# A change to a kernel

A Trainium2 kernel in raw Bass. Each change is traced through the code before it is run; then its result is given, and at the end why.

## The inputs

From the reference program:

~~~python
D_MODEL = 1024
BATCH = 1
SEQ = 512
DEPTH = 1
GRID_W = 64
CTX_LEN = 256
RET_HEADS = 8
RET_QK_DIM = 64
RET_V_DIM = 128
RET_QK_WIDTH = RET_HEADS * RET_QK_DIM
RET_V_WIDTH = RET_HEADS * RET_V_DIM
CHUNK = 128
ROPE_BASE = 10000.0
FOURIER_GROUPS = 4
FOURIER_GROUP_DIM = 128
FOURIER_WIDTH = FOURIER_GROUPS * FOURIER_GROUP_DIM
Q_OFF = 0
K_OFF = Q_OFF + RET_QK_WIDTH
V_OFF = K_OFF + RET_QK_WIDTH
G_OFF = V_OFF + RET_V_WIDTH
F_OFF = G_OFF + RET_V_WIDTH
IN_COLS = F_OFF + FOURIER_WIDTH
N_BRANCHES = 2
FFN_DIM = 2816
CONV_W = 3
N_MOD = 6
EPS = 1e-6
A_GROUPS = 8
A_WIDTH = 1024
A_GROUP_DIM = A_WIDTH // A_GROUPS
N_HEADS = 16
N_KV_HEADS = 4
HEAD_DIM = 64
B_WIDTH = N_HEADS * HEAD_DIM
KV_WIDTH = N_KV_HEADS * HEAD_DIM
WINDOW = 128
BLOCK = 128
N_EXPERTS = 16
CAPACITY_FACTOR = 2
D_EXPERT = 2048
OFF_U = 0
OFF_VA = OFF_U + A_WIDTH
OFF_Q = OFF_VA + A_WIDTH
OFF_K = OFF_Q + B_WIDTH
OFF_VB = OFF_K + KV_WIDTH
OFF_GATE = OFF_VB + KV_WIDTH
_drawn_inputs = setup_inputs
def setup_inputs(seed=0):
    out = dict(first_inputs(seed))
    for name, value in second_inputs(seed + 1).items():
        if name != "x":
            out[name + "_2"] = value
    return out
def setup_inputs(seed=0):
    import zlib
    import numpy as np
    out = dict(_drawn_inputs(seed))
    spreads = {}
    factors = {'b_mod': 4.787,
     'norm1_w': 4.223,
     'b_branch_gate': 8.0,
     'norm2_w': 3.28,
     'conv_b': 8.0,
     'ctx_2': 8.0,
     'c_ctx_2': 6.144,
     'b_ada_2': 5.752,
     'norm1_g_2': 8.0,
     'b_merge_gate_2': 8.0,
     'gmlp_ln_g_2': 8.0,
     'gmlp_ln_b_2': 8.0,
     'b_spatial_2': 8.0,
     'attn_sink_2': 8.0,
     'w_proj_b_2': 3.289,
     'norm2_g_2': 8.0}
    for name, (base, spread) in spreads.items():
        noise = np.random.default_rng([zlib.crc32(name.encode()), seed]).standard_normal(out[name].shape)
        drawn = base * np.exp(spread * noise) if base else spread * noise
        out[name] = __import__('jax').numpy.asarray(drawn.astype(out[name].dtype))
    for name, factor in factors.items():
        out[name] = (out[name] * factor).astype(out[name].dtype)
    return out
~~~

## The kernel

This version passes the check below. Parts that the changes do not touch are left out, as marked.

~~~python
from contextlib import ExitStack
import numpy as np
import concourse.bass as bass
from concourse import mybir
F32 = mybir.dt.float32
F32R = mybir.dt.float32r
ALU = mybir.AluOpType
ACT = mybir.ActivationFunctionType
AX = mybir.AxisListType
P = 128
D = 1024
KT = D // P
L = 512
TT = L // P
LC = 256
CT = LC // P
SLOTS = 6
RAW = 3
HIGH = 3
ESLOTS = 8
SLOT = 4096
# ... lines 22 to 60 left out
class Banks:
    def __init__(self):
        self.tiles, self.where, self.units = [], {}, []
    def add(self, name, by, width=1):
        if width == 2 and len(self.units) % 2:
            self.units.append(None)
        i = len(self.tiles)
        assert name not in self.where, name
        nth = sum(1 for t in self.tiles if t[1] == by) + 1
        self.tiles.append((name, by, len(self.units), nth, width))
        self.where[name] = i
        self.units += [i] * width
    def bank(self, name):
        return self.tiles[self.where[name]][2] % 8
    def before(self, name):
        _, _, u, _, w = self.tiles[self.where[name]]
        need = {}
        for v in range(u, u + w):
            for back in range(v - 8, -1, -8):
                if self.units[back] is not None:
                    _, by, _, nth, _ = self.tiles[self.units[back]]
                    need[by] = max(need.get(by, 0), nth)
                    break
# ... lines 84 to 91 stand in the diff
        b.add((tag, "wide"), "D")
    def mod_step(tag, c):
        if c:
            b.add((tag, "T", c - 1), "D")
        if c < PE_MODS:
            b.add((tag, c), "A")
    def merge(tag):
        for i, (kind, part, nq) in enumerate(MERGE):
            for n in range(4):
# ... lines 101 to 120 stand in the diff
        for t in range(TT):
            b.add(("v", hh, t), "D")
            if (hh, t) == (1, 1):
# ... lines 124 to 172 left out
    for hh in range(2):
# ... lines 174 to 198 left out
        for hh in range(2):
# ... lines 200 to 206 left out
def build_two_blocks(nc, x, c, ctx, c_ctx, w_mod, b_mod, norm1_w, w_in, ret_decay_f, ret_decay_b,
# ... lines 208 to 215 left out
    with es:
# ... lines 217 to 222 left out
        slots, slots_r = zip(*(two_types(f"weights{i}", SLOT) for i in range(SLOTS)))
        hT, hT_r = two_types("hT", KT, L)
        arena, arena_r = two_types("arena", AW)
        xT = sb("xT", KT, L)
        cst = sb("cst", NCONST)
        mean_ones = sb("mean_ones", P + 1)
        cols = sb("cols", 4, P)
        mod_cols, mod_cols2 = sb("mod_cols", 48, 2), sb("mod_cols2", 48, 2)
        scale_a = sb("scale_a", 3, KT)
# ... lines 232 to 250 left out
        def slot(i, k):
            return slots[i % SLOTS][:, :].rearrange("p (k n) -> p k n", k=k)
        names = """landed0 landed1 landed2 landed3 landed4 landed5 landed6 landed7 chunk_free tile_full freed_a freed_d consts_in
            vecs_in conv_in bcast_in dve_chain pool_chain ones_ready silu_ready mods_ready high_ready low_ready
            loads_turn merged_high merged_low branch_high branch_low act_high act_low h_plain
            h_rounded h4_ready sq_ready sum_ready quarter_high final_ready root_ready ctx_squared x_squared g_quarter recip_ready scaled h_ready rope_cos rope_in q_ready kw_ready
            decay_ready qdec_ready dist_in table_in table_arg table_exp table_ready o_square g_ready
            merged_ready conv_mid gelu_ready act_ready ln_ready ln_stats ln_root ya_ready exp_done
# ... lines 259 to 265 stand in the diff
        def tile(name):
            w = banks.tiles[banks.where[name]][4]
            k = banks.bank(name)
            return ps[:, k * 512:k * 512 + 512 * w]
# ... lines 270 to 278 left out
        def wait_full(eng, name):
            eng.wait_ge(S["tile_full"], banks.where[name] + 1)
            return tile(name)
        evacuated = {"A": 0, "D": 0}
        def free(name, by, last):
            _, b, _, nth, _ = banks.tiles[banks.where[name]]
            evacuated[by] += 1
            assert b == by and nth == evacuated[by], name
            if last is None:
                nc.vector.sem_inc(FREED[by], 1)
            else:
                last.then_inc(FREED[by], 1)
        def wait_freed(eng, name):
            _, by, _, nth, _ = banks.tiles[banks.where[name]]
            eng.wait_ge(FREED[by], nth)
# ... lines 294 to 296 left out
        chunk_at = {}
# ... lines 298 to 300 left out
        early = {"x": (3, x[0].rearrange("(t p) d -> p t d", p=P)),
                 ("mod1", 2): (5, kmaj(w_mod[0], 1024, 1536)),
                 "ctx": (4, ctx[0].rearrange("(t p) d -> p t d", p=P))}
        def mod1(i):
            chunk(("mod1", i), kmaj(w_mod[0], 512 * i, 512 * i + 512))
        def in1(i):
# ... lines 307 to 314 stand in the diff
        in1(6)
        mod1(5)
        for i, (kind, part, nq) in enumerate(MERGE):
# ... lines 318 to 322 left out
        def mod2(i):
# ... lines 324 to 348 left out
        order = {n: name for name, n in chunk_at.items()}
# ... lines 350 to 357 left out
        def landed(eng, name):
            if name in early:
                eng.wait_ge(S[f"landed{early[name][0]}"], 16)
                return early[name][0]
            n = chunk_at[name]
            if on_gpsimd_queue(name):
                loads = sum(on_gpsimd_queue(order[m]) for m in range(n % RAW, n + 1, RAW))
                eng.wait_ge(S[f"mod_landed{n % RAW}"], 16 * loads)
                return n % RAW
            loads = sum(queued_parts(m) for m in range(n % RAW, n + 1, RAW))
            eng.wait_ge(S[f"landed{n % RAW}"], 16 * loads)
            return n % RAW
# ... lines 370 to 373 left out
        def high_slot(i):
            return HIGH + i % 2
        def next_splits(issued, name):
            n = chunk_at[name]
            ahead = [i for i, m in enumerate(split) if m > n][:1]
            upto = ahead[0] + 1 if ahead and split[ahead[0]] <= n + 2 else len([m for m in split if m <= n])
            todo = range(issued[0], upto)
# ... lines 381 to 387 stand in the diff
                     ("in2", 6): ("vc2", 1)}
        for i in range(12):
            last_tile["mod1", i], last_tile["mod2", i] = ("mod1", i), ("mod2", i)
# ... lines 391 to 397 left out
            last_tile["up", j] = ("up", j, 3)
        def summed_mods(tag, c):
            return c - PE_MODS + 1 + (12 - PE_MODS if tag == "mod2" else 0)
        def wait_spent(sp, n):
            if order[n][0] in ("mod1", "mod2") and order[n][1] >= PE_MODS:
                sp.wait_ge(S["mod_summed"], summed_mods(*order[n]))
            elif order[n] in last_tile:
                sp.wait_ge(S["tile_full"], banks.where[last_tile[order[n]]] + 1)
            else:
                sp.wait_ge(S["chunk_free"], order[n][1] + 1)
# ... lines 408 to 420 left out
        TOKEN_ROOTS = {"n1": 1, "nc": 2, "nc2": 3}
        ctx_sums = small[:, 56:58]
        unused = at(0, TT, D)
        def squares(m, k):
            return at(4096 + 512 * k, L) if norm_tags[m] == "nf1" else sq8[:, k, :]
# ... lines 426 to 432 stand in the diff
        def m_sb(tag, c):
            return m_sbs[2 if tag == "mod2" else 1 if c >= 4 else 0][:, c % 2, :]
        h_high = slots_r[SLOTS - 1][:, :].rearrange("p (k n) -> p k n", k=KT)
        h_low = hT_r
        h_parts = (lambda k, a, b: h_high[:, k, a:b], lambda k, a, b: h_low[:, k, a:b])
        hc = at(10240, KT, LC)
        hc_highs = [at(0, 4, LC, rounded=True), at(9216, 4, LC, rounded=True)]
        hc_low = at(10240, KT, LC, rounded=True)
        hc_parts = (lambda k, a, b: hc_highs[k // 4][:, k % 4, a:b], lambda k, a, b: hc_low[:, k, a:b])
        obuf = at(0, 10, L)
        v1 = at(5120, TT, D)
        rope_cs = at(5120, 2, L)
        raw = at(6144, 2, L)
        rcos = at(7168, 2, L)
        rsin = at(8192, 2, L)
        kc = at(12288, CT, 512)
# ... lines 449 to 546 left out
        def _(sp):
            sp.dma_start(cst[:, :], consts).then_inc(S["consts_in"], 16)
            def early_load(name):
                i, src = early[name]
                k, w = src.shape[1], src.shape[2]
                sp.dma_start(slots[i][:, 0:k * w].rearrange("p (k n) -> p k n", k=k), src).then_inc(S[f"landed{i}"], 16)
            early_load("x")
            for n in range(NCH):
                if on_scalar_queue(order[n]) or on_gpsimd_queue(order[n]):
                    continue
                if n >= RAW:
# ... lines 558 to 564 stand in the diff
                        sp.dma_start(slots[sl][:, o:o + k * w].rearrange("p (k n) -> p k n", k=k),
                                     part).then_inc(S[f"landed{sl}"], 16)
                        o += k * w
                else:
# ... lines 569 to 577 stand in the diff
                    sp.dma_start(small[:, 24:40], attn_sink_2[0].partition_broadcast(P)).then_inc(S["bcast_in"], 16)
            def load(it, m):
                e, step = 2 * it + m % 2, m // 2 % STEPS
# ... lines 581 to 585 left out
                sp.dma_start(eslots[m % ESLOTS][:, :], src).then_inc(S[f"landed{m % ESLOTS}"], 16)
            sp.wait_ge(S["tile_full"], banks.where["m2", "proj", "b", 1, 3] + 1)
            load(0, SLOTS)
            for n in range(NCH - RAW, NCH):
                wait_spent(sp, n)
                load(0, n % RAW)
            for i in sorted(range(len(split) - 2, len(split)), key=high_slot):
                wait_spent(sp, split[i])
# ... lines 594 to 596 left out
            for j in range(STEPS):
                for r in range(2):
                    if r == 0:
                        sp.wait_ge(S["half_free"], 2 * j + 2)
                    else:
                        sp.wait_ge(S["chunk_free"], LOOP_FREE + 2 * j + 2)
                    for e in range(2):
                        src = w_exp_up_2[0, e, 256 * j:256 * j + 256, :].rearrange("(p r) n -> p r n", r=2)
                        sp.dma_start(eslots[2 * j + e][:, r * DE:(r + 1) * DE], src[:, r, :]).then_inc(
                            S[f"landed{2 * j + e}"], 16)
            for it in range(PAIRS):
                for m in range(2 * ESLOTS if it == 0 else 0, PAIR_CHUNKS - ESLOTS * (it == PAIRS - 1)):
                    sp.wait_ge(S["chunk_free"], LOOP_FREE + it * PAIR_CHUNKS + m - ESLOTS + 1)
                    load(it, m)
            for j in range(STEPS):
                sp.wait_ge(S["chunk_free"], LOOP_FREE + PAIRS * PAIR_CHUNKS - 2 * ESLOTS + 2 * j + 2)
                n = 4 if j == STEPS - 1 else 2
                for i in range(n):
                    for e in range(2):
                        sl, w = 2 * j + e, SLOT // n
# ... lines 617 to 619 left out
                        sp.dma_start(eslots[sl][:, i * w:(i + 1) * w], src[:, i * w:(i + 1) * w]).then_inc(done, 16)
            for t in range(TT - 1):
                sp.wait_ge(S["out_ready"], 2 * t + 2)
                sp.dma_start(out[0, t * P:(t + 1) * P, :], out_sb[:, t, :]).then_inc(S["stored"], 16)
            for hh in range(2):
                sp.wait_ge(S["out_ready"], 2 * TT - 1 + hh)
                sp.dma_start(out[0, L - P:L, hh * 512:(hh + 1) * 512],
                             out_sb[:, TT - 1, hh * 512:(hh + 1) * 512]).then_inc(S["stored"], 16)
            sp.wait_ge(S["stored"], 16 * (TT + 1))
        @block.tensor
        def _(pe):
# ... lines 631 to 637 stand in the diff
                return (slots[landed(pe, cname)][:, 0:kt * 512].rearrange("p (k n) -> p k n", k=kt),)
            def product(t, w, x, k, kt, w_range, x_range, w_first, kw=None):
                pairs = [(0, 0), (0, 1), (1, 0)] if len(w) == 2 else [(0, 0)]
                for n, (i, j) in enumerate(pairs):
# ... lines 642 to 645 left out
            def feature_tiles(cname, tnames, src, kt=KT, width=512, c0=0, between=None):
                w = parts_of(cname, kt)
                for n, tn in enumerate(tnames):
                    t = claim(pe, tn)[:, 0:width]
                    for k in range(kt):
                        last = product(t, w, src, k, kt, (c0 + n * P, c0 + n * P + P), (0, width), True)
                        if between and k == kt // 2:
                            between()
                    fill(tn, last)
            def first_tiles(cname, tnames, x, sem, ready, kt=KT, between=None):
                w = parts_of(cname, kt)
                ts = [claim(pe, tn) for tn in tnames]
                for k in range(kt):
                    pe.wait_ge(S[sem], ready + k + 1)
                    for n, t in enumerate(ts):
                        last = product(t, w, x, k, kt, (n * P, n * P + P), (0, L), True)
                        if k == kt - 1:
# ... lines 663 to 668 stand in the diff
                    o = claim(pe, tn)[:, 0:width]
                    for k in range(KT):
                        last = product(o, w, src, k, KT, (c0, c0 + width), (t * P, t * P + P), False)
                    fill(tn, last)
            def turn(name, parts):
                t = claim(pe, name)
                for o, src in parts:
                    rows = src.shape[0]
                    last = pe.transpose(t[:, o:o + rows], src, ident[0:rows, 0:rows])
                fill(name, last)
# ... lines 679 to 696 left out
            def spread(m, tag, width):
                pe.wait_ge(S["recip_ready"], m + 1)
                t = claim(pe, (tag, "wide"))
                for j in range(width // P):
                    last = pe.matmul(t[:, j * P:(j + 1) * P], recip[:, j:j + 1].broadcast_to([P, P]), ident,
                                     start=True, stop=True)
                fill((tag, "wide"), last)
            def mod_turn(tag, c):
                if c >= PE_MODS:
                    pe.wait_ge(S["mod_summed"], summed_mods(tag, c))
                    t = claim(pe, (tag, "T", c))
                    for j in range(4):
                        last = pe.matmul(t[:, j:j + 1], m_sb(tag, c)[:, j * P:(j + 1) * P], const("one"),
                                         start=True, stop=True)
                    fill((tag, "T", c), last)
                    return
                wait_freed(pe, (tag, c))
                t = claim(pe, (tag, "T", c))
                for j in range(4):
                    last = pe.matmul(t[:, 2 * j:2 * j + 2], m_sb(tag, c)[:, j * P:(j + 1) * P],
# ... lines 717 to 729 stand in the diff
                fill((tag, c), last)
            def merge(tag):
                ready = 0 if tag == "m1" else FG + KT
                for i, (kind, part, nq) in enumerate(MERGE):
# ... lines 734 to 737 left out
                    else:
                        p = "ab".index(part)
                        high, low = (h_high, h_low)[p], branch_lows[tag][p]
                        x = (lambda k, a, b, v=high: v[:, k, a:b], lambda k, a, b, v=low: v[:, k, a:b])
                        kt = branches[tag][p][1]
# ... lines 743 to 766 left out
            def out_proj(tag, mtag, m, norm_tag):
# ... lines 768 to 774 left out
                for n in range(4, KT):
                    feature_tiles((tag, 1), [(tag, n)], x, c0=n % 4 * P,
                                  between=(lambda: route_step(6)) if (tag, n) == ("out2", 7) else None)
                    if tag == "out1" and n == 6:
                        mod_turn("mod1", 11)
                    for k in {4: (0, 1, 2, 3), 5: (4,), 6: (5,), 7: ()}[n]:
# ... lines 781 to 808 stand in the diff
                t = claim(pe, "S").rearrange("p (d j e) -> p d j e", d=2, j=4)
                for d in range(2):
                    for h in range(H1):
                        o = 64 * (h % 2)
                        for tt in range(CT):
# ... lines 814 to 851 left out
            pe.wait_ge(S["q_ready"], 8)
# ... lines 853 to 871 left out
            for g in range(FG):
                for m in range(2):
                    t = claim(pe, ("fa", g, m))
                    for k, c0, n in FA_PARTS:
                        pe.wait_ge(S["f_ready"], 1 if k >= 2 else 2)
# ... lines 877 to 890 left out
            for j in range(UPN):
                if j == 0:
                    first_tiles(("up", 0), [("up", 0, n) for n in range(4)], h_parts, "h_ready", 2 * KT,
                                between=lambda: mod_step("mod2", 0))
                else:
                    feature_tiles(("up", j), [("up", j, n) for n in range(4)], h_parts)
# ... lines 897 to 899 left out
            for j in range(6):
                kt = 4 if j < 5 else 2
# ... lines 902 to 1078 left out
            def expert_chunk(it, m, rows):
                sl = m % ESLOTS
# ... lines 1081 to 1164 left out
            for it in range(PAIRS):
# ... lines 1166 to 1175 left out
                if it == PAIRS - 1:
                    pe.wait_ge(S["rows_kept"], 4)
# ... lines 1178 to 1221 left out
        def _(act_e):
            A = act_e.activation
            def copy_out(name, dst, func=ACT.Copy, width=512, **kw_):
                t = wait_full(act_e, name)[:, 0:width]
                free(name, "A", A(dst, t, func, **kw_))
# ... lines 1227 to 1242 left out
            def norm_root(m, tag, width, bias=eps_col):
                act_e.wait_ge(S["recip_ready"], m)
                copy_out(tag, root[:, 0:width // P], ACT.Sqrt, width=width // P, bias=bias)
            def norm_squares(m, tag, src, width, written=None, after=None):
# ... lines 1247 to 1254 stand in the diff
                            S["h4_ready"] if m == 6 else S["h_plain"], 1)
                    if k and high:
                        round_h(nth, k - 1, high, dst)
            def round_h(nth, k, high, src):
                act_e.wait_ge(S["h_plain"], KT * nth + k + 1)
                A(high(k, 0, src.shape[2]), src[:, k, :], ACT.Copy).then_inc(S["h_rounded"], 1)
            issued = [0]
            def prepare(name):
                for i in next_splits(issued, name):
                    sl = landed(act_e, order[split[i]])
                    if i >= 2:
                        wait_spent(act_e, split[i - 2])
                    else:
                        wait_full(act_e, (("xT", 7), ("cT", 3))[i])
                    n = split_words(i)
                    A(slots_r[high_slot(i)][:, 0:n], slots[sl][:, 0:n], ACT.Copy).then_inc(S["high_ready"], 1)
            def mod_load(tag, c):
                n = chunk_at[tag, c]
                wait_spent(act_e, n - RAW)
                act_e.dma_start(slot(n % RAW, KT), chunks[n][0]).then_inc(S[f"landed{n % RAW}"], 16)
            def half_high(kind, i, q):
# ... lines 1276 to 1280 left out
                A(slots_r[high_slot(at_split)][:, c], slots[split[at_split] % RAW][:, c], ACT.Copy).then_inc(
                    S["quarter_high"], 1)
                if q == 1:
                    act_e.wait_ge(S["quarter_high"], QUARTERS[kind, i] + 2)
                    act_e.sem_inc(S["high_ready"], 1)
            def mod_silu(vi):
                for r in range(2):
                    A(sc_pad[:, :, r], cols[:, vi, 8 * r:8 * r + 8], ACT.Silu).then_inc(S["silu_ready"], 1)
            def mod_rows(tag, c, ahead=True):
                if ahead:
                    prepare((tag, c))
                if c >= 2:
                    wait_full(act_e, (tag, "T", c - 2))
                copy_out((tag, c), m_sb(tag, c))
            def rope_raw(tag, i, g, rawbuf, scale):
                if g >= 2:
                    act_e.wait_ge(S["rope_cos"], g - 1)
                    act_e.wait_ge(S["q_ready"], g - 1)
                copy_out((tag, i), rawbuf[:, i % 2, :], ACT.Copy, scale=scale)
            def branch_highs(tag, p, ks):
                for k in ks:
                    A((h_high, h_low)[p][:, k, :], branch_views[tag][p][:, k, :], ACT.Copy).then_inc(
                        S["branch_high"], 1)
            def merge_gates(tag, vi):
                for i, (kind, part, nq) in enumerate(MERGE):
# ... lines 1306 to 1329 left out
                    if i == 7:
                        wait_full(act_e, (tag, "proj", "a", 1, 3))
                        for k in range(KT):
                            act_e.wait_ge(S["merged_ready"], (0 if tag == "m1" else KT) + k + 1)
                            A(h_high[:, k, :], merge_views[tag][0][:, k, :], ACT.Copy).then_inc(S["merged_high"], 1)
# ... lines 1335 to 1340 left out
            for i, r, v in rows:
                flat = v if len(v.shape) == 1 else v.rearrange("a n -> (a n)")
# ... lines 1343 to 1371 stand in the diff
            norm_affine(1, hc, LC, lambda k: scale_a[:, 1, k:k + 1], lambda k: mod_cols[:, k, 1:2],
                        hc_parts[0], 1)
            act_e.wait_ge(S["bcast_in"], 48)
            A(ea, decay, ACT.Exp).then_inc(S["decay_exp"], 1)
            act_e.wait_ge(S["decay_ready"], 1)
            for d in range(2):
                for t in range(CT):
                    c0 = CONST["age"][0] + 2 * d + t
                    A(ctxw[:, d, t, :], lg[:, 8 * d:8 * d + 8], ACT.Exp, scale=cst[:, c0:c0 + 1]).then_inc(
                        S["decay_exp"], 1)
# ... lines 1382 to 1391 stand in the diff
                    wait_full(act_e, ("o", j - 1, 1))
                    act_e.wait_ge(S["qdec_ready"], 2 * j)
                A(qdec[:, 0, :], tpos, ACT.Exp, scale=qcol[:, 0, j:j + 1]).then_inc(S["table_in"], 1)
# ... lines 1395 to 1404 left out
            def g_high(q):
# ... lines 1406 to 1412 left out
                A(slots_r[high_slot(g_split)][:, c], slots[split[g_split] % RAW][:, c], ACT.Copy).then_inc(
# ... lines 1414 to 1427 left out
            for j in range(H1 // 2 + 1):
# ... lines 1429 to 1433 left out
                if j == H1 // 2:
# ... lines 1435 to 1437 left out
                    act_e.sem_inc(S["high_ready"], 1)
# ... lines 1439 to 1519 left out
                    act_e.sem_inc(S["high_ready"], 1)
# ... lines 1521 to 1692 left out
        def _(ve):
# ... lines 1694 to 1698 left out
            def wide(v, *shape):
                return v.broadcast_to(list(shape))
            issued = [0]
            def prepare(name):
                for i in next_splits(issued, name):
                    sl, n = split[i] % RAW, split_words(i)
                    ve.wait_ge(S["high_ready"], i + 1)
                    ve.tensor_tensor(slots_r[sl][:, 0:n], slots[sl][:, 0:n],
                                     slots_r[high_slot(i)][:, 0:n].bitcast(F32), ALU.subtract).then_inc(
                        S["low_ready"], 1)
            def half_low(kind, i, q):
# ... lines 1710 to 1712 left out
                sl = split[at_split] % RAW
# ... lines 1714 to 1718 left out
            def low_h(nth, k, high, low, src):
                ve.wait_ge(S["h_rounded"], KT * nth + k + 1)
                ve.tensor_tensor(low(k, 0, src.shape[2]), src[:, k, :], high(k, 0, src.shape[2]).bitcast(F32),
                                 ALU.subtract).then_inc(S["h_ready"], 1)
# ... lines 1723 to 1737 left out
            def mod_columns(tag, c):
                cc, vi = (mod_cols, 0) if tag == "mod1" else (mod_cols2, 3)
                t = wait_full(ve, (tag, "T", c))
                b = cols[:, vi, V1["b_mod"] + 4 * c:V1["b_mod"] + 4 * c + 4]
                if c >= PE_MODS:
                    free((tag, "T", c), "D", ve.tensor_tensor(cc[:, 4 * c:4 * c + 4, 0], t[:, 0:4], b, ALU.add))
                    return
                free((tag, "T", c), "D", ve.tensor_tensor(
                    cc[:, 4 * c:4 * c + 4, :], t[:, 0:8].rearrange("p (a b) -> p a b", b=2),
                    wide(b.unsqueeze(2), P, 4, 2), ALU.add))
# ... lines 1748 to 1783 left out
            def rope_halves(tag, i, g, cs, rawbuf, rsinbuf, rcosbuf, dst):
                wait_freed(ve, (tag, i))
                if g in (0, 8):
                    ve.wait_ge(S["rope_in"], 16 if g == 0 else 32)
                for o in range(0, P, 32):
                    q = o + 32 if o % 64 == 0 else o - 32
                    last = ve.tensor_tensor(rsinbuf[q:q + 32, i % 2, :], rawbuf[o:o + 32, i % 2, :],
                                            cs[o:o + 32, 1, :], ALU.mult)
                link(last)
                ve.wait_ge(S["rope_cos"], g + 1)
                ve.tensor_tensor(dst, rsinbuf[:, i % 2, :], rcosbuf[:, i % 2, :], ALU.add).then_inc(S["q_ready"], 1)
# ... lines 1795 to 1798 left out
                free(name, "D", ve.tensor_tensor(dst.rearrange("p (h e) -> p h e", e=DV), t,
                                                 wide(negmean[:, 4:8].unsqueeze(2), P, 4, DV), ALU.add))
            def merged_rest(tag, k):
                ve.wait_ge(S["merged_high"], (0 if tag == "m1" else KT) + k + 1)
                ve.tensor_tensor(merged_low[tag][:, k, :], merge_views[tag][0][:, k, :],
                                 h_high[:, k, :].bitcast(F32), ALU.subtract).then_inc(S["merged_low"], 1)
            def branch_rest(tag, p):
                done = (0 if tag == "m1" else FG + KT) + (branches[tag][0][1] if p else 0)
                for k in range(branches[tag][p][1]):
                    ve.wait_ge(S["branch_high"], done + k + 1)
                    ve.tensor_tensor(branch_lows[tag][p][:, k, :], branch_views[tag][p][:, k, :],
                                     (h_high, h_low)[p][:, k, :].bitcast(F32), ALU.subtract).then_inc(
# ... lines 1811 to 1828 left out
                        free(name, "D", ve.tensor_tensor(v, t, v, ALU.mult))
# ... lines 1830 to 1842 left out
                    free(name, "D", ve.scalar_tensor_tensor(xT[:, n, :], t, cc[:, gate + n, 0:1], xT[:, n, :],
                                                            ALU.mult, ALU.add))
            def projected(tag, cc):
                prepare((tag, 0))
                if tag == "out2":
                    ve.wait_ge(S["router_in"], 16)
                    ve.tensor_tensor(sc_pad[:, :, NE:2 * NE], sc_pad[:, :, 0:NE],
                                     wide(scale_a[:, 2, :].unsqueeze(2), P, KT, NE), ALU.mult).then_inc(
                                         S["router_w"], 1)
                residual([(tag, n) for n in range(4)], 16, cc)
                if tag == "out1":
# ... lines 1854 to 1857 left out
                    prepare((tag, 1))
                    residual([(tag, 6)], 16, cc, 6)
                    mod_columns("mod1", 11)
                    residual([(tag, 7)], 16, cc, 7)
                    return
                free("rbias", "D", ve.tensor_copy(route_bias, wait_full(ve, "rbias")[:, 0:NE]))
# ... lines 1864 to 1893 stand in the diff
            ve.tensor_scalar(lg, ea, -1.0, None, ALU.mult).then_inc(S["decay_ready"], 1)
            ve.wait_ge(S["decay_ready"], 1)
            for o in (0, 64):
# ... lines 1897 to 1899 left out
            ve.tensor_scalar(qcol[:, 2, :], qcol[:, 1, :], -float(L + 1), None, ALU.mult).then_inc(
                S["decay_ready"], 1)
            for i in range(4):
                rope_halves("qk1", i, i, rope_cs, raw, rsin, rcos, obuf[:, 2 + 2 * i, :])
            prepare(("in1", 1))
            wait_freed(ve, ("kc", CT - 1))
            ve.wait_ge(S["decay_exp"], 5)
            for d in range(2):
                for t in range(CT):
                    ve.tensor_tensor(kw[:, d, t, :].rearrange("p (h e) -> p h e", e=DK),
                                     kc[:, t, :].rearrange("p (h e) -> p h e", e=DK),
                                     wide(ctxw[:, d, t, :].unsqueeze(2), P, H1, DK), ALU.mult).then_inc(
                                         S["kw_ready"], 1)
            for i in range(4):
                rope_halves("qk1", 4 + i, 4 + i, rope_cs, raw, rsin, rcos, obuf[:, 3 + 2 * i, :])
            ve.wait_ge(S["q_ready"], 8)
            for hh in range(2):
                if hh == 0:
                    prepare(("in1", 2))
                for t in range(CT):
                    centred(("vc", hh, t), vc[:, t, hh * 512:(hh + 1) * 512])
                for t in range(TT):
                    centred(("v", hh, t), v1[:, t, hh * 512:(hh + 1) * 512])
                    if (hh, t) == (1, 1):
                        ss = wait_full(ve, "S")
                        free("S", "D", ve.tensor_copy(state[:, :, :, :].rearrange("p d j e -> p (d j e)"), ss))
            def finish_head(j, g):
                wait_freed(ve, ("var", j, g))
                link(ve.reciprocal(rinvs[j][g], rinvs[j][g]))
                ve.tensor_tensor(obuf[:, 2 * j + g, :], obuf[:, 2 * j + g, :], rinvs[j][g], ALU.mult).then_inc(
# ... lines 1930 to 1943 left out
            sl = split[g_split] % RAW
# ... lines 1945 to 1949 left out
            ve.wait_ge(S["high_ready"], g_split + 1)
            last.then_inc(S["low_ready"], 1)
# ... lines 1952 to 1956 left out
            for n in range(KT):
# ... lines 1958 to 1960 left out
                ve.tensor_tensor(obuf[:, n, :], at(10240 + 512 * n, L), obuf[:, n, :], ALU.mult).then_inc(
# ... lines 1962 to 1964 left out
            for t in range(2):
# ... lines 1966 to 1968 left out
                if t:
                    last.then_inc(S["f_ready"], 1)
# ... lines 1971 to 1973 left out
            ve.tensor_tensor(f_tok[:, 1, :], f_sums[:, 0, :], f_sums[:, 1, :], ALU.subtract).then_inc(
# ... lines 1975 to 2003 left out
                    free(("up", j, n), "D", ve.scalar_tensor_tensor(
                        conv[:, n, 0:L - 1], t[:, 1:L], cols[:, 2, f:f + 1], conv[:, n, 0:L - 1],
                        ALU.mult, ALU.add))
# ... lines 2007 to 2030 left out
            for n in range(KT):
                residual([("down", n)], 40, mod_cols, n)
                for q in {0: (0,), KT - 1: (1, 2, 3)}.get(n, ()):
                    ve.wait_ge(S["quarter_high"], QUARTERS["in2", 0] + q + 1)
                    c = slice(q * SLOT // 4, (q + 1) * SLOT // 4)
                    sl = split[first_in2] % RAW
# ... lines 2037 to 2140 left out
            def gate_low(q):
                sl = split[gate_split] % RAW
# ... lines 2143 to 2236 left out
            ve.tensor_tensor(rank[0:NE, :], rank[0:NE, :], chosen[0:NE, :], ALU.mult).then_inc(S["rank_masked"], 1)
# ... lines 2238 to 2442 left out
~~~

## The check

Each version is built for the chip and then run in the instruction-level simulator with its race detector on. The run must end, and the outputs must be finite and agree with the reference within bounds. A version can fail by a data race, a semaphore race, a deadlock, NaN or inf, wrong values, a read of memory that it has not written, or a refusal by the build. The simulator fills memory that was never written with NaN and refuses most reads of bytes that still belong to an earlier tile.

## Change 1, to the kernel above

~~~diff
--- before.py
+++ after.py
@@ -84,8 +84,9 @@
         return sorted(need.items())
 def plan_banks():
     b = Banks()
-    b.add("vecs", "D")
     for k in range(KT):
+        if k == 4:
+            b.add("vecs", "D")
         b.add(("xT", k), "AD"[k % 2])
     def norm(tag):
         b.add(tag, "A")
@@ -101,20 +102,22 @@
                 b.add((tag, kind, part, nq, n), "A" if kind == "gate" else "D")
             if tag == "m1" and i < 4:
                 b.add(("mod1", "T", 6 + i), "D")
-    mod_step("mod1", 0)
-    b.add(("n1", "wide"), "D")
-    for c in range(1, 4):
-        mod_step("mod1", c)
+    for c in range(4):
+        b.add(("mod1", c), "A")
+        if c == 1:
+            b.add(("n1", "wide"), "D")
+        else:
+            b.add(("mod1", "T", max(c - 1, 0)), "D")
     b.add(("mod1", "T", 3), "D")
     for k in range(KT // 2):
         b.add(("cT", k), "DA"[k // 2])
+    for i in range(4):
+        b.add(("qk1", i), "A")
     b.add(("nc", "wide"), "D")
     for i in range(4):
-        b.add(("qk1", i), "A")
+        b.add(("qk1", 4 + i), "A")
     for t in range(CT):
         b.add(("kc", t), "A")
-    for i in range(4):
-        b.add(("qk1", 4 + i), "A")
     for hh in range(2):
         for t in range(CT):
             b.add(("vc", hh, t), "D")
@@ -259,7 +262,7 @@
             kdup_ready mask_ready as_half as_full nm_ready sink_arg sink_exp at_full at_kept_a at_kept_d
             r_ready pv_full pv_free row_ready aff_exp router_in router_w aff_ready rank_ready sel_ready wsel_full
             wsel_ready xe_full xe_low xe_high gate_full up_full silu_done hm_ready hmt_full hmt_ready y_ready sc_full x_added
-            f_ready stored decay_exp stage2_in mod_summed half_free xe_first xe_first_kept aff_read chosen_ready rank_masked last0 last1 last2 last3 late0 late1 late2 rows_full rows_kept
+            f_ready stored decay_exp stage2_in first_half0 first_half1 first_low mod_summed half_free xe_first xe_first_kept aff_read chosen_ready rank_masked last0 last1 last2 last3 late0 late1 late2 rows_full rows_kept
             yg_ready tok_full tok_squared tok_root tok_recip out_ready mod_landed0 mod_landed1 mod_landed2""".split()
         S = {n: es.enter_context(nc.semaphore(n)) for n in names}
         FREED = {"A": S["freed_a"], "D": S["freed_d"]}
@@ -307,8 +310,8 @@
             chunk(("in1", i), kmaj(w_in[0], 512 * i, 512 * i + 512))
         mod1(0)
         mod1(1)
+        mod1(3)
         in1(0)
-        mod1(3)
         for i in range(1, 6):
             in1(i)
         mod1(4)
@@ -381,7 +384,7 @@
             issued[0] = max(issued[0], upto)
             return todo
         last_tile = {("down", 5): ("cT2", 3),
-                     ("in1", 0): ("qk1", 3), ("in1", 1): ("qk1", 7), ("in1", 2): ("v", 0, 3),
+                     ("in1", 0): ("qk1", 3), ("in1", 1): ("kc", CT - 1), ("in1", 2): ("v", 0, 3),
                      ("in1", 3): ("v", 1, 3), ("in1", 4): ("g", 3), ("in1", 5): ("g", 7), ("in1", 6): ("f", 3),
                      ("in2", 0): ("u", 3), ("in2", 1): ("u", 7), ("in2", 2): ("va", 0, 3),
                      ("in2", 3): ("va", 1, 3), ("in2", 4): ("q2", 3), ("in2", 5): ("q2", 7),
@@ -426,7 +429,8 @@
         final_w = cols[:, 0, V1["final"]:V1["final"] + KT]
         final_root, eps_squared = small[:, 48:56], small[:, 6:7]
         first_in2 = split.index(chunk_at["in2", 0])
-        QUARTERS = {("up", 1): 0, ("in2", 0): 2, ("in2", 1): 6}
+        QUARTERS = {("in1", 0): 0, ("up", 1): 2, ("in2", 0): 4, ("in2", 1): 8}
+        HALVED = {("mod1", 3): "first_half0", ("in1", 0): "first_half1"}
         root, recip = small[:, 40:44], small[:, 44:48]
         rows_v = at(5120, 4, P)
         m_sbs = [at(5632, 2, L), at(4096, 2, L), at(16384, 2, L)]
@@ -558,7 +562,11 @@
                     wait_spent(sp, n - RAW)
                 sl = n % RAW
                 src = chunks[n]
-                if len(src) == 1 or src[0].shape[2] == D:
+                if order[n] in HALVED:
+                    v = slot(sl, KT)
+                    sp.dma_start(v[:, 0:4, :], src[0][:, 0:4, :]).then_inc(S[HALVED[order[n]]], 16)
+                    sp.dma_start(v[:, 4:8, :], src[0][:, 4:8, :]).then_inc(S[f"landed{sl}"], 16)
+                elif len(src) == 1 or src[0].shape[2] == D:
                     o = 0
                     for part in src:
                         k, w = part.shape[1], part.shape[2]
@@ -569,9 +577,9 @@
                     v = slot(sl, 8)
                     sp.dma_start(v[:, :, 0:256], src[0]).then_inc(S[f"landed{sl}"], 16)
                     sp.dma_start(v[:, :, 256:512], src[1]).then_inc(S[f"landed{sl}"], 16)
+                if order[n] == ("mod1", 1):
+                    early_load(("mod1", 2))
                 if order[n] == ("in1", 0):
-                    early_load(("mod1", 2))
-                if order[n] == ("mod1", 3):
                     early_load("ctx")
                     for k, v in enumerate((ret_decay_f[0], ret_decay_b[0])):
                         sp.dma_start(small[:, 8 + 8 * k:16 + 8 * k], v.partition_broadcast(P)).then_inc(S["bcast_in"], 16)
@@ -631,7 +639,10 @@
             def parts_of(cname, kt=KT):
                 if chunk_at[cname] in split:
                     i = split.index(chunk_at[cname])
-                    pe.wait_ge(S["low_ready"], i + 1)
+                    if cname == ("in1", 0):
+                        pe.wait_ge(S["first_low"], 1)
+                    else:
+                        pe.wait_ge(S["low_ready"], i + 1)
                     sl = chunk_at[cname] % RAW, high_slot(i)
                     low, high = (slots_r[q][:, 0:split_words(i)].rearrange("p (k n) -> p k n", k=kt) for q in sl)
                     return high, low
@@ -663,6 +674,8 @@
                             fill(tnames[n], last)
                     if between and k == kt // 2 - 1:
                         between()
+                    if cname == ("in1", 0) and k == kt // 2 - 1:
+                        pe.wait_ge(S["low_ready"], 1)
             def token_tiles(cname, tnames, src, c0=0, width=512, t0=0):
                 w = parts_of(cname)
                 for t, tn in enumerate(tnames, t0):
@@ -717,13 +730,18 @@
                                      const("modsel"), start=True, stop=True)
                 fill((tag, "T", c), last)
             def mod_step(tag, c):
-                if c:
+                if c and tag == "mod2":
                     mod_turn(tag, c - 1)
                 if c >= PE_MODS:
                     return
-                w = slot(landed(pe, (tag, c)), KT)
+                halved = (tag, c) in HALVED
+                w = slot(chunk_at[tag, c] % RAW if halved else landed(pe, (tag, c)), KT)
                 t = claim(pe, (tag, c))
                 for k in range(KT):
+                    if halved and k == 0:
+                        pe.wait_ge(S[HALVED[tag, c]], 16)
+                    if halved and k == 4:
+                        landed(pe, (tag, c))
                     g = 32 * (k % 4)
                     last = pe.matmul(t[g:g + 32, :], sc_pad[:, k, :], w[:, k, :],
                                      start=(k < 4), stop=(k >= 4), tile_position=(0, g))
@@ -781,28 +799,32 @@
                         if tag == "out2":
                             route_step(k)
             pe.wait_ge(S["consts_in"], 16)
-            pe.wait_ge(S["vecs_in"], 16 * 15)
-            pe.wait_ge(S["conv_in"], 16 * 3)
-            turn("vecs", [(i * P, rows_v[0:r, i, :]) for i, r in enumerate((104, 88, 88, 104))])
             w = slot(landed(pe, "x"), TT)
             for k in range(KT):
+                if k == 4:
+                    pe.wait_ge(S["vecs_in"], 16 * 15)
+                    pe.wait_ge(S["conv_in"], 16 * 3)
+                    turn("vecs", [(i * P, rows_v[0:r, i, :]) for i, r in enumerate((104, 88, 88, 104))])
                 turn(("xT", k), [(t * P, w[:, t, k * P:(k + 1) * P]) for t in range(TT)])
             pe.wait_ge(S["ones_ready"], 4)
             pe.wait_ge(S["silu_ready"], 2)
-            mod_step("mod1", 0)
-            spread(0, "n1", L)
-            for c in range(1, 4):
+            for c in range(4):
                 mod_step("mod1", c)
+                if c == 1:
+                    spread(0, "n1", L)
+                else:
+                    mod_turn("mod1", max(c - 1, 0))
             mod_turn("mod1", 3)
-            w = slot(landed(pe, "ctx"), TT)
-            for k in range(KT // 2):
-                turn(("cT", k), [(j * LC + t * P, w[:, t, (2 * k + j) * P:(2 * k + j + 1) * P])
-                                 for j in range(2) for t in range(CT)])
+            def first_context():
+                w = slot(landed(pe, "ctx"), TT)
+                for k in range(KT // 2):
+                    turn(("cT", k), [(j * LC + t * P, w[:, t, (2 * k + j) * P:(2 * k + j + 1) * P])
+                                     for j in range(2) for t in range(CT)])
+            first_tiles(("in1", 0), [("qk1", i) for i in range(4)], h_parts, "h_ready", 0, between=first_context)
             spread(1, "nc", LC)
-            first_tiles(("in1", 0), [("qk1", i) for i in range(4)], h_parts, "h_ready", 0)
+            feature_tiles(("in1", 1), [("qk1", 4 + i) for i in range(4)], h_parts)
             pe.wait_ge(S["h_ready"], 16)
             token_tiles(("in1", 1), [("kc", t) for t in range(CT)], hc_parts)
-            feature_tiles(("in1", 1), [("qk1", 4 + i) for i in range(4)], h_parts)
             def context_state():
                 pe.wait_ge(S["kw_ready"], 4)
                 wait_freed(pe, ("vc", 1, CT - 1))
@@ -1247,8 +1269,10 @@
                 A(small[:, 4:5], eps_col, ACT.Sqrt)
                 square_tiles(m, src, width, written, after=after)
                 norm_root(m, tag, width)
-            def norm_affine(m, dst, width, a, shift, high=None, nth=None):
+            def norm_affine(m, dst, width, a, shift, high=None, nth=None, between=None):
                 for k in range(KT + 1):
+                    if between and k == 3:
+                        between()
                     if k < KT:
                         act_e.wait_ge(S["scaled"], KT * m + k + 1)
                         A(dst[:, k, 0:width], dst[:, k, 0:width], ACT.Identity, bias=shift(k), scale=a(k)).then_inc(
@@ -1343,29 +1367,44 @@
                 n = flat.shape[0] // P
                 act_e.dma_start(rows_v[r:r + n, i, :], flat.rearrange("(r p) -> r p", p=P)).then_inc(S["vecs_in"], 16)
             act_e.wait_ge(S["ones_ready"], 4)
-            wait_freed(act_e, "vecs")
-            mod_silu(0)
             x_tok = slots[landed(act_e, "x")][:, :].rearrange("p (t d) -> p t d", t=TT)
             x_sums = small[:, 60:64]
             for k in range(0, KT, 2):
+                if k == 4:
+                    wait_freed(act_e, "vecs")
+                    mod_silu(0)
+                if k == KT - 2:
+                    copy_out(("xT", k), xT[:, k, :])
+                    mod_rows("mod1", 0, ahead=False)
                 last = token_squares(x_tok, x_sums, (k // 2,))
-                if k == KT - 2:
-                    last.then_inc(S["x_squared"], 1)
-                copy_out(("xT", k), xT[:, k, :])
+                if k < KT - 2:
+                    copy_out(("xT", k), xT[:, k, :])
+            last.then_inc(S["x_squared"], 1)
             act_e.wait_ge(S["x_squared"], 1)
             token_root(0, x_sums, TT)
-            mod_rows("mod1", 0, ahead=False)
-            mod_rows("mod1", 1, ahead=False)
-            prepare(("mod1", 1))
-            mod_rows("mod1", 2, ahead=False)
-            mod_rows("mod1", 3, ahead=False)
+            for n in range(1, 4):
+                mod_rows("mod1", n, ahead=False)
+            def first_half(q):
+                if q:
+                    landed(act_e, ("in1", 0))
+                else:
+                    act_e.wait_ge(S[HALVED["in1", 0]], 16)
+                    wait_full(act_e, ("xT", KT - 1))
+                half = slice(q * SLOT // 2, (q + 1) * SLOT // 2)
+                A(slots_r[high_slot(0)][:, half], slots[chunk_at["in1", 0] % RAW][:, half], ACT.Copy).then_inc(
+                    S["quarter_high"], 1)
+                if q:
+                    act_e.wait_ge(S["quarter_high"], 2)
+                    act_e.sem_inc(S["high_ready"], 1)
+            first_half(0)
+            act_e.wait_ge(S["mods_ready"], 1)
+            norm_affine(0, hT, L, lambda k: scale_a[:, 0, k:k + 1], lambda k: mod_cols[:, k, 0:1],
+                        h_parts[0], 0, between=lambda: first_half(1))
+            issued[0] = 1
             c_tok = slots[landed(act_e, "ctx")][:, 0:CT * D].rearrange("p (t d) -> p t d", t=CT)
             token_squares(c_tok, ctx_sums, range(CT)).then_inc(S["x_squared"], 1)
             act_e.wait_ge(S["x_squared"], 2)
             token_root(1, ctx_sums, CT)
-            act_e.wait_ge(S["mods_ready"], 1)
-            norm_affine(0, hT, L, lambda k: scale_a[:, 0, k:k + 1], lambda k: mod_cols[:, k, 0:1],
-                        h_parts[0], 0)
             for k in range(2, KT // 2):
                 copy_out(("cT", k), hc[:, 2 * k:2 * k + 2, :].rearrange("p a b -> p (a b)"))
             prepare(("in1", 0))
@@ -1382,10 +1421,10 @@
             for i in range(4):
                 rope_raw("qk1", i, i, raw, DK ** -0.5)
             prepare(("in1", 1))
+            for i in range(4, 8):
+                rope_raw("qk1", i, i, raw, 1.0)
             for t in range(CT):
                 copy_out(("kc", t), kc[:, t, :])
-            for i in range(4, 8):
-                rope_raw("qk1", i, i, raw, 1.0)
             prepare(("in1", 2))
             def decayed_queries(j):
                 if j:
@@ -1864,30 +1903,41 @@
                 residual([(tag, 4)], 16, cc, 4)
                 prepare((tag, 1))
                 residual([(tag, n) for n in range(5, KT)], 16, cc, 5)
-            wait_full(ve, "vecs")
-            for i, r in enumerate((104, 88, 88, 104)):
-                last = ve.tensor_copy(cols[:, i, 0:r], tile("vecs")[:, i * P:i * P + r])
-            free("vecs", "D", last)
             for k in range(1, KT, 2):
+                if k == 5:
+                    wait_full(ve, "vecs")
+                    for i, r in enumerate((104, 88, 88, 104)):
+                        last = ve.tensor_copy(cols[:, i, 0:r], tile("vecs")[:, i * P:i * P + r])
+                    free("vecs", "D", last)
                 free(("xT", k), "D", ve.tensor_copy(xT[:, k, :], wait_full(ve, ("xT", k))))
+            mod_columns("mod1", 0)
             norm_recip(0, "n1", L)
             norm_scale(0, "n1", xT, hT, L)
-            mod_columns("mod1", 0)
-            mod_columns("mod1", 1)
-            prepare(("mod1", 1))
-            mod_columns("mod1", 2)
-            mod_columns("mod1", 3)
+            for n in range(1, 4):
+                mod_columns("mod1", n)
             mod_scales("mod1", (0, 1))
+            def first_half(q):
+                ve.wait_ge(S["quarter_high"], q + 1)
+                half = slice(q * SLOT // 2, (q + 1) * SLOT // 2)
+                sl = chunk_at["in1", 0] % RAW
+                if q:
+                    ve.wait_ge(S["high_ready"], 1)
+                ve.tensor_tensor(slots_r[sl][:, half], slots[sl][:, half], slots_r[high_slot(0)][:, half].bitcast(F32),
+                                 ALU.subtract).then_inc(S["low_ready" if q else "first_low"], 1)
+            first_half(0)
+            for k in range(KT):
+                low_h(0, k, *h_parts, hT)
+                if k == 2:
+                    first_half(1)
+            issued[0] = 1
             norm_recip(1, "nc", LC)
             for k in range(KT // 4):
                 free(("cT", k), "D", ve.tensor_copy(hc[:, 2 * k:2 * k + 2, :].rearrange("p a b -> p (a b)"),
                                                     wait_full(ve, ("cT", k))))
-            for k in range(KT):
-                low_h(0, k, *h_parts, hT)
             for k in (1, 3):
                 wait_freed(ve, ("cT", k))
+            prepare(("in1", 0))
             norm_scale(1, "nc", hc, hc, LC)
-            prepare(("in1", 0))
             for k in range(KT):
                 low_h(1, k, *hc_parts, hc)
             ve.wait_ge(S["decay_exp"], 1)
~~~

### Trace

1. The hunks in order, without judgement.
 - `plan_banks`: "vecs" moves between xT3 and xT4. The mod1 tiles become 0, T0, 1, n1 wide, 2, T1, 3, T2, T3. qk1 0..3 move ahead of nc wide, and qk1 4..7 move ahead of kc.
 - Names: adds semaphores `first_half0`, `first_half1` and `first_low`.
 - Chunks: mod1 3 becomes chunk 2 (slot 2), and in1 0 becomes chunk 3 (slot 0).
 - `last_tile["in1", 1]` becomes ("kc", CT - 1).
 - `QUARTERS` shifts by 2; `HALVED` is added.
 - Sync queue: two half loads for the halved chunks; the early loads of mod1 2 and ctx are re-keyed.
 - Tensor: `parts_of`, `first_tiles` and `mod_step` get half waits. The opening is reordered, and qk1 4..7 come before kc.
 - Scalar: `norm_affine` gets `between`, the opening is reordered, `first_half` is added, and rope_raw 4..7 come before the kc copies.
 - Vector: the opening is reordered, `first_half` is added, and the hunk ends at the `decay_exp` 1 wait.

2. Bank plan, in tile numbers: xT0..3 0..3, vecs 4, xT4..7 5..8, mod1 0 9, T0 10, mod1 1 11, n1 wide 12, mod1 2 13, T1 14, mod1 3 15, T2 16, T3 17, cT0..3 18..21, qk1 0..3 22..25, nc wide 26, qk1 4..7 27..30, kc 31..32. The tensor fills follow this: for c=1 it runs `spread(0, "n1", L)`, otherwise `mod_turn("mod1", max(c - 1, 0))`. The vector frees run xT1, xT3, vecs, xT5, xT7, T0, n1 wide, T1..T3, cT0, cT1, nc wide. The scalar frees run xT0, 2, 4, 6, mod1 0..3, cT2, cT3, then qk1 0..3, qk1 4..7, kc. Both orders satisfy `nth == evacuated[by]`.

3. Does the claim of qk1 0..3 before the cT fills inside `between` break the order? `ts = [claim(pe, tn) for tn in tnames]` waits on tiles 14..17, all of them mod tiles. The cT tiles use banks 2..5, and qk1 0..3 use 6, 7, 0, 1. The cT fills come at k=3 and the qk1 fills at k=7, so `tile_full` keeps plan order. No overlap is found.

4. Opening, for a cycle. The scalar engine at k=4 waits for vecs to be freed; the vector engine frees it after xT1 and xT3, and the tensor engine turned it before xT4. At k=6 the scalar engine copies xT6 and then mod1 0. That tile needs `silu_ready` 2, given at k=4. The vector engine's T0 needs mod1 0 freed, which is done. `token_root(0, ...)` follows, giving the recip for n1 wide. `mod_rows` for 2 and 3 wait T0 and T1, and T1 is filled after mod1 2 and before mod1 3. This part advances.

5. Half loads. For mod1 3, n=2: `landed2` counts one part, and k=0..3 wait `first_half0` 16, with `landed` at k=4. For in1 0, n=3, slot 0: `range(0, 4, 3)` covers chunks 0 and 3, so `landed0` must reach 32; the second half brings it there, and the first half goes to `first_half1`. Chunk 3 is issued only after `wait_spent(sp, 0)`, so these increments cannot be mixed with chunk 0's. The Trainium skill says only the full 16 means that all the data of a DMA has landed; each half waits its full count.

6. Split of in1 0. The scalar engine writes slot 3 (`high_slot(0)`), where x stood. It has waited xT7 full and `x_squared` 1, so the readers of x have finished. `quarter_high` becomes 1 then 2, and the shifted `QUARTERS` gives up1 base 2, in2 0 base 4 and in2 1 base 8, consistent with two and four increments. Vector raises `first_low` for words 0..2047 (k 0..3) and `low_ready` 1 for the rest. The tensor engine waits `low_ready` 1 after k=3.

7. Can these halves lock up? On the scalar engine `first_half(1)` runs before affine k=3, when `h_rounded` is 2, and needs only the load. On the vector engine low_h k=2 needs `h_rounded` 3, which comes after it. `first_half(1)` there then finds `quarter_high` 2. The tensor engine at k=3 needs `h_ready` 4, which follows. No cycle. Later `prepare(("in1", 0))` with `issued` 1 takes i=1 (chunk 4) on both engines; `high_ready` and `low_ready` reach 2.

8. Context. Scalar's token_root(1) does not depend on the tensor engine, so `recip_ready` 2 arrives for `spread(1, "nc", LC)`. The vector engine copies cT0 and cT1 and waits cT3; the scalar engine frees cT2 and cT3 after the affine. nc wide's bank predecessor is cT0. Closed.

9. The rope and kc reorder. Which engine waits on which? The scalar stream is now rope_raw 0..3, `prepare(("in1", 1))`, then
 `for i in range(4, 8): rope_raw("qk1", i, i, raw, 1.0)`, then `copy_out(("kc", t), kc[:, t, :])`.
 `rope_raw` has, for g >= 2, `act_e.wait_ge(S["q_ready"], g - 1)`. Values: g=4 wants 3, g=5 wants 4, g=6 wants 5, g=7 wants 6.

10. The printed `q_ready` producer is the last line of `rope_halves`: `.then_inc(S["q_ready"], 1)`, once per call. Eight calls match the wait for 8. The vector stream, in lines that no hunk alters, is: rope_halves 0..3, `prepare(("in1", 1))`, `wait_freed(ve, ("kc", CT - 1))`, `ve.wait_ge(S["decay_exp"], 5)`, four kw products, and only then rope_halves 4..7.

11. By hand: after rope_halves 0..3, `q_ready` is 4. Scalar passes g=4 (3) and g=5 (4), copying qk1 4 and 5. At g=6 it waits for 5. The fifth increment is rope_halves g=4, behind the vector engine's wait for kc 1 to be freed. That wait asks for `freed_a` at the nth of kc 1. In the new plan qk1 6, qk1 7, kc 0 and kc 1 are all A tiles still not freed, so the count is four short. Those frees come only from scalar instructions behind g=6.

12. Can another line break it? The tensor engine can fill qk1 4..7 and kc: kc's bank predecessors are qk1 1 and 2, already freed. It evacuates nothing. `free` asserts that A tiles are freed in plan order, so the freed count for kc cannot come from elsewhere. Scalar and vector queues are strict FIFO by the Trainium skill's PSUM page, so no later instruction passes a blocked one. In the old order the kc copies preceded rope_raw 4..7, so the vector wait was met before `q_ready` 5 was needed; the reorder on the tensor and scalar engines has no match on the vector side.

13. Remaining places. `wait_spent` for in1 1 on kc 1 agrees with the new tensor order. The rope table load is in omitted lines and is not judged. The m_sb rows at 5632..6656 are read by T2 and T3 before qk1 is filled, so scalar's raw writes at 6144 come later.

14. Weighing: the splits, banks and counts close. The certain fault, on every schedule, is the circle in step 11: scalar at rope_raw g=6 waits for `q_ready` 5, and vector waits for kc 1, which scalar frees later. No earlier failure was found in the printed lines. The forecast is a hang in the first block's rope stage.

Verdict before the run: it deadlocks (chance of passing: 3 in 100).

### Result

The version deadlocked.

~~~text
DeadlockException: Deadlock detected!
simulate(): machine quiescent with 40 timeline(s) still parked — deadlock:
  core 0 I-10454: parked on SemWait { wait: SyncWait { sync_type: semaphore, id: 146, ant_name: Some("q_ready"), wait_mode: sem_ge_imm, wait_value: Some(5), wait_reg: None }, receive_overhead_ns: 4 }
  core 0 I-1097: parked on SemWait { wait: SyncWait { sync_type: semaphore, id: 110, ant_name: Some("freed_a"), wait_mode: sem_ge_imm, wait_value: Some(17), wait_reg: None }, receive_overhead_ns: 29 }
~~~

## Trying a fix

Step 11 found this fault: I-10454, waiting for q_ready 5, is rope_raw g=6, while rope_halves g=4 stands behind kc 1, needing freed_a 20. The message omits that wait; its freed_a 17 belongs to qk1 6. Vector must finish rope_halves 4..7 before waiting for kc.

~~~diff
--- before.py
+++ after.py
@@ -1953,4 +1953,6 @@
                 rope_halves("qk1", i, i, rope_cs, raw, rsin, rcos, obuf[:, 2 + 2 * i, :])
             prepare(("in1", 1))
+            for i in range(4):
+                rope_halves("qk1", 4 + i, 4 + i, rope_cs, raw, rsin, rcos, obuf[:, 3 + 2 * i, :])
             wait_freed(ve, ("kc", CT - 1))
             ve.wait_ge(S["decay_exp"], 5)
@@ -1961,6 +1963,4 @@
                                      wide(ctxw[:, d, t, :].unsqueeze(2), P, H1, DK), ALU.mult).then_inc(
                                          S["kw_ready"], 1)
-            for i in range(4):
-                rope_halves("qk1", 4 + i, 4 + i, rope_cs, raw, rsin, rcos, obuf[:, 3 + 2 * i, :])
             ve.wait_ge(S["q_ready"], 8)
             for hh in range(2):
~~~

With rope_halves 4..7 ahead of the kc wait, q_ready reaches 5 and 6, so scalar passes g=6 and g=7 and then frees both kc tiles. The four kw products still wait for those frees and for decay_exp 5, and they precede every wait on kw_ready. Counts stay the same. Left-out Pool lines that make rope_cos, or the place of kw, could hide a second fault, but the order now matches the scalar one, so a pass is likely. Chance of passing: 82 in 100.

The patched version passed the check.

The run confirms that the hang is gone and that no second fault showed; the patched version was not run on a chip. The patch cures the fault. It gives up the four kw products ahead of rope_halves 4..7 and keeps the whole change. "they precede every wait on kw_ready" is not shown: the printed `pe.wait_ge(S["kw_ready"], 4)` is on the tensor engine, and left-out lines may hold others.

## Why change 1 failed

Two in-order engines must take work that they hand to each other in compatible orders. The rule comes from the code's semaphores together with the Trainium skill's PSUM page: scalar and vector queues are strict FIFO. Before the change, scalar copied kc ahead of rope_raw 4..7, which protected the same vector lines. A chip would hang too (not run).

The trace in hindsight. Steps 9 to 11 decided it, and they hold. Recounted: the waits 3, 4, 5, 6 hold; freed A tiles are 16 of 20, so "four short" holds; kc in tiles 31 and 32 follows qk1 1 and 2. The trace did not foretell the `freed_a` 17 wait, which is likely the tensor engine claiming the tile of ("v", 0, 2), a consequence of the hang. The patched version keeps the half loads, the in1 0 split and the bank plan, so the doubts of steps 3 and 5 to 8 are settled for the simulator. Step 8 is wrong that scalar's `token_root(1, ...)` does not depend on the tensor engine: it stands behind `norm_affine(0, ...)`, which waits on `mods_ready` and `scaled`, and these follow from tensor fills of the mod1 tiles and of n1 wide. Those fills come earlier in the tensor stream, so no circle arises there. The recip in step 4, `queued_parts` in step 5 and `claim` rest partly on left-out lines.

To carry over. When a change reorders work that one in-order engine signals to others, walk the stream of each engine that trades semaphores with it, the unedited lines included, and count at each wait whether the needed increment sits behind a wait on the reordered work.
